# A change to a kernel

A Trainium2 kernel in raw Bass. Each change is traced through the code before it is run; then its result is given, and at the end why.

## The inputs

From the reference program:

~~~python
D_MODEL = 1024
BATCH = 1
SEQ = 512
DEPTH = 2
DEC_BATCH = 8
DEC_SEQ = 1
PAST_LEN = 2048
PAGE_SIZE = 128
N_MIXERS = 2
NSA_HEADS = 16
NSA_KV_HEADS = 4
HEAD_DIM = 64
NSA_GROUP = NSA_HEADS // NSA_KV_HEADS
NSA_Q = NSA_HEADS * HEAD_DIM
NSA_KV = NSA_KV_HEADS * HEAD_DIM
NSA_IN = NSA_Q + 6 * NSA_KV + 3 * NSA_HEADS
BLOCK = 64
TOP_BLOCKS = 16
N_LOCAL_BLOCKS = 2
WINDOW = 512
QUERY_BLOCK = 16
FORCE_SCORE = 1e4
HGRN_HEADS = 8
HGRN_DK = D_MODEL // HGRN_HEADS
HGRN_DV = D_MODEL // HGRN_HEADS
HGRN_CHUNK = 64
N_BUCKETS = 32
MAX_DISTANCE = 1024
D_FF = ((8 * D_MODEL + 3 * 256 - 1) // (3 * 256)) * 256
N_NSA = (DEPTH + 1) // 2
N_HGRN = DEPTH // 2
kernel_name = "nsa_hgrn2_hybrid_step"
_drawn_inputs = setup_inputs
def setup_inputs(seed: int = 0) -> dict:
    key = jax.random.key(seed)
    ks = jax.random.split(key, 24)
    n_pages = PAST_LEN // PAGE_SIZE
    n_used = DEC_BATCH * n_pages
    pool = n_used + (n_used + 3) // 4
    win_buf = min(WINDOW, PAST_LEN)
    nrm = jax.random.normal
    f32 = jnp.float32
    page_table = jax.random.permutation(ks[0], pool)[:n_used].reshape(DEC_BATCH, n_pages).astype(jnp.int32)
    return {
        "x_prompt": nrm(ks[1], (BATCH, SEQ, D_MODEL), f32),
        "x_sample": nrm(ks[2], (DEC_BATCH, DEC_SEQ, D_MODEL), f32),
        "cache_cmp_kv": nrm(ks[3], (N_NSA, pool, PAGE_SIZE, 2, NSA_KV_HEADS, HEAD_DIM), f32),
        "cache_slc_kv": nrm(ks[4], (N_NSA, pool, PAGE_SIZE, 2, NSA_KV_HEADS, HEAD_DIM), f32),
        "state_win_kv": nrm(ks[5], (N_NSA, DEC_BATCH, win_buf, 2, NSA_KV_HEADS, HEAD_DIM), f32),
        "state_hgrn": 0.5 * nrm(ks[6], (N_HGRN, DEC_BATCH, HGRN_HEADS, HGRN_DK, HGRN_DV), f32),
        "page_table": page_table,
        "norm_w": 1.0 + 0.05 * nrm(ks[7], (DEPTH, 4, D_MODEL), f32),
        "nsa_w_in": nrm(ks[8], (N_NSA, D_MODEL, NSA_IN), f32) * D_MODEL ** -0.5,
        "nsa_w_out": nrm(ks[9], (N_NSA, NSA_Q, D_MODEL), f32) * NSA_Q ** -0.5,
        "nsa_cmp_pe": 0.1 * nrm(ks[10], (N_NSA, 2, BLOCK, HEAD_DIM), f32),
        "nsa_cmp_w1": nrm(ks[11], (N_NSA, 2, BLOCK * HEAD_DIM, HEAD_DIM), f32) * (BLOCK * HEAD_DIM) ** -0.5,
        "nsa_cmp_w2": nrm(ks[12], (N_NSA, 2, HEAD_DIM, HEAD_DIM), f32) * HEAD_DIM ** -0.5,
        "rel_bias": 0.5 * nrm(ks[13], (N_BUCKETS, NSA_HEADS), f32),
        "hgrn_w_in": nrm(ks[14], (N_HGRN, D_MODEL, 4 * D_MODEL), f32) * D_MODEL ** -0.5,
        "hgrn_w_out": nrm(ks[15], (N_HGRN, D_MODEL, D_MODEL), f32) * D_MODEL ** -0.5,
        "hgrn_norm_w": 1.0 + 0.05 * nrm(ks[16], (N_HGRN, HGRN_DV), f32),
        "hgrn_lb_logits": nrm(ks[17], (DEPTH, HGRN_HEADS * HGRN_DK), f32),
        "ffn_w_gu": nrm(ks[18], (DEPTH, D_MODEL, 2 * D_FF), f32) * D_MODEL ** -0.5,
        "ffn_w_down": nrm(ks[19], (DEPTH, D_FF, D_MODEL), f32) * D_FF ** -0.5,
    }
def setup_inputs(seed=0):
    import zlib
    import numpy as np
    out = dict(_drawn_inputs(seed))
    spreads = {}
    factors = {}
    for name, (base, spread) in spreads.items():
        noise = np.random.default_rng([zlib.crc32(name.encode()), seed]).standard_normal(out[name].shape)
        drawn = base * np.exp(spread * noise) if base else spread * noise
        out[name] = __import__('jax').numpy.asarray(drawn.astype(out[name].dtype))
    for name, factor in factors.items():
        out[name] = (out[name] * factor).astype(out[name].dtype)
    return out
~~~

## The kernel

This version passes the check below. Parts that the changes do not touch are left out, as marked.

~~~python
import math
from contextlib import ExitStack
import numpy as np
import concourse.bass as bass
from concourse import mybir
F32 = mybir.dt.float32
F32R = mybir.dt.float32r
I32 = mybir.dt.int32
ALU = mybir.AluOpType
ACT = mybir.ActivationFunctionType
AX = mybir.AxisListType.X
P = 128
D_MODEL = 1024
KC = D_MODEL // P
SEQ = 512
NB = 8
# ... lines 17 to 19 left out
PAST = 2048
PAGES = PAST // P
POOL = 160
HEADS, KVH, HD = 16, 4, 64
# ... lines 24 to 28 left out
WIN = 512
# ... lines 30 to 60 left out
class Core:
    def __init__(self, nc, ctx):
        self.nc = nc
        sb = lambda n, s, d=F32: ctx.enter_context(nc.sbuf_tensor(n, s, d))
        sem = lambda n: ctx.enter_context(nc.semaphore(n))
# ... lines 66 to 80 left out
def pairs(ap):
# ... lines 82 to 104 left out
def linear(c, name, w, n_units, subs, kcs, src, evac, nxt, scale=None, beside=None, norm=None, early=None, late=None, work=None, unrolled=False, first=None, start=0, opening=None, behind=None):
    nc = c.nc
    tiles = n_units * subs
# ... lines 108 to 111 left out
    with ExitStack() as ctx:
        ps = first.ps if first is not None else \
            [ctx.enter_context(nc.psum_tensor(f"{name}_ps{j}", [P, 2, 512], F32)) for j in range(per)]
        if work is not None:
            work.use_banks(ps[2:4])
        wh, wl = first.ws if first is not None else \
            [ctx.enter_context(nc.sbuf_tensor(f"{name}_w_{n}", [P, 2, kcs * P], F32R)) for n in ("hi", "lo")]
        if cut_here:
            xh, xl = [ctx.enter_context(nc.sbuf_tensor(f"{name}_x_{n}", [P, kcs, T], F32R)) for n in ("hi", "lo")]
            x_hi, x_lo = [nc.alloc_semaphore(f"{name}_x_{n}_cut") for n in ("hi", "lo")]
# ... lines 122 to 125 left out
        if norm is not None:
            summed, inverse, rooted, scaled, squared, added, own_done = [nc.alloc_semaphore(f"{name}_{n}") for n in
# ... lines 128 to 189 left out
        def _(sp):
# ... lines 191 to 228 left out
        def _(act):
            def cut(i, s):
                act.wait_ge(c.loaded[s], i * 16 + 16 * base_load[s])
                slot_free(act, i, s)
                act.activation(wh[:, s % 2, 0:kcs * P], c.ring[:, s, 0:kcs * P], ACT.Copy).then_inc(c.hi_cut[s], 1)
            def cut_source():
                if post is not None:
                    root(1)
                for k in range(kcs):
# ... lines 238 to 241 left out
                    act.activation(xh[:, k, :], src[:, k, :], ACT.Copy,
                                   scale=1.0 if scale is None else scale[:, k:k + 1]).then_inc(x_hi, 1)
# ... lines 244 to 259 left out
        def _(dve):
# ... lines 261 to 280 left out
            def inverse_mean(sums):
                own.link(dve.tensor_scalar(pairs(c.rstd[:, :]), sums[:, :, 0:TH], 1.0 / D_MODEL, EPS, ALU.mult, ALU.add))
                dve.reciprocal(c.rstd[:, :], c.rstd[:, :]).then_inc(inverse, 1)
            def update(k):
# ... lines 285 to 288 left out
                if k % 2 == 0:
                    dve.wait_ge(scaled, k + 1)
                    dve.tensor_tensor(src[:, k, :], src[:, k, :], y[:, 0, :], ALU.add).then_inc(x_new[0], 1)
# ... lines 292 to 314 left out
        def _(pool):
            if opening is not None:
                opening.gpsimd(pool)
            if post is not None:
                for k in range(1, kcs, 2):
                    pool.wait_ge(scaled, k + 1)
                    pool.tensor_tensor(src[:, k, :], src[:, k, :], y[:, 1, :], ALU.add).then_inc(x_new[1], 1)
# ... lines 322 to 326 left out
        def _(pe):
# ... lines 328 to 399 left out
def evac_swiglu(c, Hh, Hl, a_t, g_t, sems):
    a_act, made, used = sems
    base_free = list(c.freed)
    def evac(eng, ps, j, i, ready):
        if j is None:
            if eng is c.nc.gpsimd:
                for m in range(2):
                    eng.sem_inc(used[m], 1)
# ... lines 408 to 431 left out
class Crossing:
    def __init__(self, c, name, Y, post_w, scale, xs, bank, sq, ssq, by_pool):
        sem = lambda n: c.nc.alloc_semaphore(f"{name}_{n}")
        self.c, self.Y, self.post_w, self.scale, self.xs = c, Y, post_w, scale, xs
        self.bank, self.sq, self.ssq, self.by_pool = bank, sq, ssq, by_pool
# ... lines 437 to 442 left out
    def add(self, pool, x, total, new):
        pool.wait_ge(self.squared, x + 1)
        pool.wait_ge(self.added, x + 1)
        pool.tensor_tensor(total, total, new, ALU.add).then_inc(self.added, 1)
# ... lines 447 to 450 left out
    def mean(self, dve, own, h):
        r = self.c.rstd[:, COLS[h]]
        own.link(dve.tensor_scalar(r, self.bank[:, h, 0:TH], 1.0 / D_MODEL, EPS, ALU.mult, ALU.add))
        dve.reciprocal(r, r).then_inc(self.inverse, 1)
# ... lines 455 to 474 left out
    def cut(self, act, h, k):
        t = COLS[h]
        act.wait_ge(self.x_new, h * KC + k + 1)
        act.activation(self.xs[0][:, k, t], self.c.X[:, k, t], ACT.Copy, scale=self.scale[:, k:k + 1]).then_inc(self.x_hi, 1)
# ... lines 479 to 488 left out
    def gather(self, pool, k):
        pool.wait_ge(self.x_squared, k + 1)
        total = self.ssq[:, COLS[0]]
        if k == 1:
            pool.wait_ge(self.summed, 1)
            pool.tensor_tensor(total, self.sq[:, 0, :], self.sq[:, 1, :], ALU.add).then_inc(self.x_added, 2)
        else:
            pool.wait_ge(self.x_added, k)
            pool.tensor_tensor(total, total, self.sq[:, k % 2, :], ALU.add).then_inc(self.x_added, 1)
# ... lines 498 to 507 left out
class Layer:
# ... lines 509 to 511 left out
    def __init__(self, c, name, w, nxt, post_w, scale, hidden, xs, ws, sq, ssq, ps, x_ready=None, out=None):
        nc = c.nc
        sem = lambda n: nc.alloc_semaphore(f"{name}_{n}")
# ... lines 515 to 599 left out
    def scalar(self, act):
        c, ps, Y, mid, end = self.c, self.ps, self.c.XW, self.mid, self.end
        def cut(n, slot, at=None, kcs=KC):
# ... lines 603 to 607 left out
            act.activation(self.w_hi[slot][:, 0:kcs * P], c.ring[:, s, 0:kcs * P], ACT.Copy).then_inc(c.hi_cut[s], 1)
        def out(n, half=None):
# ... lines 610 to 619 left out
            act.activation(y, src, ACT.Copy).then_inc(self.half_out if first else c.psum_free[j], 1)
        def down_out(u, half=None):
# ... lines 622 to 627 left out
            act.activation(y, src, ACT.Copy).then_inc(self.down_half_out if first else c.psum_free[j], 1)
        head, tail = slice(0, 2 * P), slice(2 * P, KC * P)
        act.wait_ge(c.loaded[0], 16 * self.loads[0])
        act.activation(self.w_hi[0][:, head], c.ring[:, 0, head], ACT.Copy).then_inc(self.first_hi, 1)
        for k in range(KC):
            act.activation(self.source[0][:, k, :], Y[:, k, :], ACT.Copy).then_inc(self.s_hi, 1)
            if k == 1:
                act.activation(self.w_hi[0][:, tail], c.ring[:, 0, tail], ACT.Copy).then_inc(c.hi_cut[0], 1)
# ... lines 636 to 706 left out
    def vector(self, dve):
# ... lines 708 to 710 left out
        def cut(n, slot, at=None, kcs=KC):
# ... lines 712 to 762 left out
        dve.reciprocal(c.rstd[:, :], c.rstd[:, :]).then_inc(mid.inverse, 1)
# ... lines 764 to 811 left out
    def gpsimd(self, pool):
        c, mid, end, ssq = self.c, self.mid, self.end, self.mid.ssq
        def mixed(n, half=None):
# ... lines 815 to 874 left out
        def gate_up(bank, slot, halves=(0, 1), first=None, each=None):
# ... lines 876 to 976 left out
CHUNKS = ((0, 16), (1, 16), (2, 11), (3, 11), (0, 10), (1, 16), (3, 16), (2, 11), (0, 11), (1, 10))
# ... lines 978 to 980 left out
    return sum(n for _, n in CHUNKS[:g])
# ... lines 982 to 985 left out
class Attention:
    def __init__(self, c, ctx, HT, kcT, vcS, arena):
# ... lines 988 to 993 left out
        self.T_bias = carve(self.rows_c, NB * 4 * P, 2, 2, SEQ)
        self.Vtok = carve(self.rows_c, NB * 4 * P + 4 * SEQ, TILES, 4 * P)
        self.qz = carve(HT[:, CK_U:CK_U + 4, :].rearrange("p u t -> p (u t)"), 0, 512)
        self.gT = sb("gT", [P, TILES, 48])
# ... lines 998 to 1000 left out
        self.bias = sb("sample_bias", [P, PAST + WIN + NBLK + 1])
# ... lines 1002 to 1005 left out
        self.bias_in = [nc.alloc_semaphore(f"bias_tiles{x}_loaded") for x in range(2)]
def load_bias_tiles(eng, d, at, u):
    src = bass.AP(d["bias_skew"].tensor, P - 1 + 2 * u * SKEW, [[HEADS * SKEW - 1, P], [SKEW, 2], [1, SEQ]])
    eng.dma_start(at.T_bias[:, u % 2], src).then_inc(at.bias_in[u % 2], 16)
class Opening:
    def __init__(self, c, d, tabs, oh, R, loaded, small, row_out):
        nc = c.nc
        sem = lambda n: nc.alloc_semaphore(f"opening_{n}")
# ... lines 1014 to 1036 left out
    def gpsimd(self, pool):
        c = self.c
        pool.memset(c.ones[:, :], 1.0).then_inc(self.ones_made, 1)
        for s in range(RING - 1):
            pool.sem_inc(c.psum_free[s], 1)
# ... lines 1042 to 1048 left out
    def rows(self, eng, bank):
# ... lines 1050 to 1059 left out
def compress(c, d, at, tabs, first_in, ring_in, w1, w1_in, kcBD, v_rep, skew_out, kv_saved):
# ... lines 1061 to 1065 left out
    with ExitStack() as ctx:
        sem = lambda n: nc.alloc_semaphore(f"cmp_{n}")
# ... lines 1068 to 1086 left out
        rows_in = [[sem(f"rows{s}_loaded_by_{q}") for s in range(4)] for q in ("sp", "pool")]
        chunk_done = [sem(f"rows{s}_products") for s in range(4)]
# ... lines 1089 to 1096 left out
        far_biased, far_out = sem("sample_bias"), sem("sample_bias_copied")
        scores, shifted, expd, probs, turned, turned_out, bd_done = [sem(n) for n in
# ... lines 1099 to 1102 left out
        rows = lambda g: flat[CHUNKS[g][0]].rearrange("p (g n) -> p g n", n=512)
# ... lines 1104 to 1123 left out
        def _(sp):
# ... lines 1125 to 1133 left out
            sp.dma_start(at.bias[0:N_BUCKETS + 1, :], d["onehot_sample"]).then_inc(far_onehots, 16)
# ... lines 1135 to 1142 left out
            sp.dma_start(at.slots[2], d["win_kv"][WIN_BANKS - 1]).then_inc(at.slot_in[2], 16)
# ... lines 1144 to 1153 left out
        def _(pool):
# ... lines 1155 to 1157 left out
        def _(pe):
            def chunk(g):
# ... lines 1160 to 1166 left out
                for t in range(TP):
                    for kv in range(2):
                        col = kv * 256 + t * 8
# ... lines 1170 to 1202 left out
            def turn_scores():
                pe.wait_ge(bias_out, 1)
                pe.wait_ge(tok_out, 2)
                for r in range(2):
# ... lines 1207 to 1209 left out
                    mm.then_inc(scores, 1)
# ... lines 1211 to 1253 left out
            mm.then_inc(turned, 1)
# ... lines 1255 to 1267 left out
        def _(act):
# ... lines 1269 to 1278 left out
            act.activation(pe_w[:, 0:1], b[1][:, PR:PR + 1], ACT.Copy).then_inc(pe_out, 1)
# ... lines 1280 to 1287 left out
            for r in range(2):
                act.wait_ge(score_rows, r + 1)
                act.activation(score_row[:, r, :], b[r][:, :], ACT.Copy).then_inc(score_rows_out, 1)
            act.wait_ge(shifted, 1)
            act.activation(S, S, ACT.Exp).then_inc(expd, 1)
            def far(j):
                first, n = FAR[j]
                act.wait_ge(far_biased, j + 1)
                act.activation(at.bias[:, first:first + n], b[4 + j % 2][:, 0:n], ACT.Copy).then_inc(far_out, 1)
# ... lines 1297 to 1304 left out
        def _(dve):
# ... lines 1306 to 1320 left out
            dve.sem_inc(pairs_ready, 1)
            dve.wait_ge(gates_turned, 1)
            dve.tensor_copy(at.gT[:, :, :], b[3][:, 0:192].rearrange("p (i n) -> p i n", i=TILES)).then_inc(gates_out, 1)
# ... lines 1324 to 1333 left out
            dve.sem_inc(bias_out, 1)
# ... lines 1335 to 1340 left out
            dve.sem_inc(kc_ready, 1)
            dve.wait_ge(second, 2)
            own.link(dve.tensor_copy(v_rep[:, :], b[1][:, 0:P]))
            dve.sem_inc(v_copied, 1)
# ... lines 1345 to 1351 left out
            for r in range(2):
                cols = slice(4 * r, 4 * r + 4)
                dve.wait_ge(scores, r + 1)
# ... lines 1355 to 1363 left out
            for g2 in range(2):
                dve.tensor_tensor(at.BDv[:, :, g2, :],
                                  v_rep[:, g2 * HD:(g2 + 1) * HD].unsqueeze(1).broadcast_to([P, 8, HD]),
                                  mask.rearrange("p (c g) -> p c g", g=2)[:, :, g2].unsqueeze(2)
                                  .broadcast_to([P, 8, HD]), ALU.mult).then_inc(bd_done, 1)
            dve.wait_ge(expd, 1)
# ... lines 1370 to 1372 left out
            own.link(dve.tensor_tensor(sm.rearrange("p (i h) -> p i h", i=TILES),
                                       sm.rearrange("p (i h) -> p i h", i=TILES), at.gT[:, :, 0:16], ALU.mult))
            dve.tensor_tensor(S, S, wide(sm), ALU.mult).then_inc(probs, 1)
            dve.wait_ge(turned, 1)
            dve.tensor_copy(at.PT[:, :], b[3][:, :]).then_inc(turned_out, 1)
            dve.wait_ge(kv_saved, 16 * GATE_U)
            own.link(dve.memset(at.qz, 0.0))
            for par in range(2):
                for g in range(GP):
                    for g2 in range(2):
                        rows_g = slice(g2 * HD, (g2 + 1) * HD)
                        first = par * 80 + g * 40 + g2
                        own(dve.tensor_scalar(at.qz[rows_g].rearrange("p (q x) -> p q x", q=4)[:, :, first:first + 7:2],
                                              c.XW[rows_g, g * REP:(g + 1) * REP, SEQ + par:T:2].rearrange("p r q -> p q r"),
                                              HD ** -0.5, None, ALU.mult))
            dve.wait_ge(second, 3)
            own(dve.tensor_copy(at.kcT[:, :], b[0][:, :]))
# ... lines 1390 to 1407 stand in the diff
    NI = 2 * HEADS // 2
    STEPS = 3 * NI
# ... lines 1410 to 1415 stand in the diff
        arena, ring = at.arena, at.ring_flat
        free = HT[:, CK_U:CK_U + 4, :].rearrange("p u t -> p (u t)")
        Sb = [[carve(arena, 4160 + (h * 2 + j) * SEQ, SEQ) for j in range(2)] for h in range(2)]
        E = [[carve(arena, 6208 + (h * 4 + j) * SEQ, SEQ) for j in range(4)] for h in range(2)]
        ET = [[carve(arena, 10304 + (h * 3 + j) * SEQ, SEQ) for j in range(3)] for h in range(2)]
        nm, rs, sc = [carve(arena, 13376 + j * 8 * NI, 8 * NI) for j in range(3)]
        qz, acc_w, O = at.qz, carve(free, 512, 512), carve(free, 1024, 2, 2 * P)
        cmpO, par_ident = carve(free, 1536, 2 * P), carve(free, 1792, 2, P)
        acc_s = HT[:, GATE_U, 0:512]
        Ss, Es = [[carve(ring, 4096 + (j * 2 + k) * P, P) for k in range(2)] for j in range(2)]
        Pcmp, gsum, bmaskT = carve(ring, 4608, 2, P), carve(ring, 4864, P), ring[0:NB, 4992:4992 + P]
        Sc, pc, pcg = [carve(ring, 5120 + j * NBLK, NBLK) for j in range(3)]
        score, drop = [carve(ring, 5216 + j * (NBLK + 1), NBLK + 1) for j in range(2)]
        bmask, top = carve(ring, 5290, NB), carve(ring, 5300, 8)
# ... lines 1430 to 1439 stand in the diff
        weighted, turned, turned_out, mixed = [[sem(f"{n}{h}") for h in range(2)] for n in
            ("weighted", "turned", "turned_out", "mixed")]
        merged, const_in = sem("merged"), sem("constants_loaded")
        blocks_scored, blocks_shifted, blocks_exp, blocks_ready, imp_made, imp_read, selected = [sem(f"blocks_{n}") for n in
            ("scored", "shifted", "exp", "probs", "importance", "importance_read", "selected")]
        s_scored, s_biased, s_exp, s_mixed, s_added, s_done, s_turned, s_own = [sem(f"sample_{n}") for n in
            ("scored", "biased", "exp", "mixed", "added", "summed", "turned", "chain")]
        k_patched, v_patched = sem("window_k_patched"), sem("window_v_patched")
        win_out = [sem(f"window_out{n}") for n in range(WIN_BANKS)]
        block = ctx.enter_context(nc.Block())
        def of(s):
            u, br, b = s // 6, s // 3 % 2, s % 3
            return u, br, STEP_TILES[b]
        def first_unit(s):
            return 8 * (s // 3) + (0, 4, 6)[s % 3]
        def units(s, h):
            _, _, tiles = of(s)
            k, col = first_unit(s) + h * len(tiles), 0
            for x, i in enumerate(tiles):
                w = (i + 1) * P
                yield k + x, i, col, w
# ... lines 1461 to 1467 stand in the diff
        window_of = lambda n: (n + WIN_BANKS - 1) % WIN_BANKS
        bias_at = lambda n: PAST + window_of(n) * P if n < WIN_BANKS else (n - WIN_BANKS) * P
        mixes_to = lambda n: order.index(TURN[n]) + 1
        def loads(n):
            return sum(16 if m < WIN_BANKS else 16 * NB for m in range(n + 1) if slot_of(m) == slot_of(n))
        @block.sync
        def _(sp):
            def load_bank(n):
                x = slot_of(n)
                if n < WIN_BANKS:
                    sp.dma_start(at.slots[x], d["win_kv"][window_of(n)]).then_inc(at.slot_in[x], 16)
                    return
                at_page = [b * PAGES + n - WIN_BANKS for b in range(NB)]
                pages = [sp.value_load(c.pages[0:1, j:j + 1], min_val=0, max_val=POOL - 1) for j in at_page]
                sp.wait_ge(s_mixed, mixes_to(n - SLOTS))
                if n - SLOTS < WIN_BANKS:
# ... lines 1484 to 1496 left out
            for n in range(WIN_BANKS):
                save_window(n)
            for n in range(WIN_BANKS, BANKS):
                load_bank(n)
            sp.wait_ge(s_mixed, BANKS + 1)
            for s in range(RING):
                load_tile(sp, c, d["nsa_w_out"], s, s, KC)
            sp.dma_start(c.X[:, :, :], d["x"]).then_inc(c.x_in, 16)
            for n in range(WIN_BANKS):
                sp.wait_ge(win_out[n], 16)
        @block.tensor
# ... lines 1508 to 1515 stand in the diff
                        mm = pe.matmul(score_bank(s, h)[:, col:col + w], c.XW[rows, u, i * P:(i + 1) * P],
                                       HT[rows, SK_U + 4 * br + u // REP, 0:w], start=True, stop=True)
                    mm.then_inc(scored, 1)
            def turn(s):
                n = bank_of.get(s)
                for h in range(2):
                    pe.wait_ge(weighted[h], s + 1)
                    if s:
                        pe.wait_ge(turned_out[h], s)
                    for j in range(width(s) // P):
                        mm = pe.transpose(ps_t[h][:, j * P:(j + 1) * P], E[h][s % 4][:, j * P:(j + 1) * P], c.ident[:, :])
                    if n is not None and h == 0:
                        pe.wait_ge(s_exp, n + 1)
                        mm = pe.transpose(ps_t[0][:, 3 * P:4 * P], Es[n % 2], c.ident[:, :])
                    if s == BLOCKS_TURN:
                        pe.wait_ge(blocks_ready, 2)
                        mm = pe.transpose(ps_t[h][:, 3 * P:4 * P], Pcmp[:, h], c.ident[:, :])
                    mm.then_inc(turned[h], 1)
            def mix(s):
                u, br, tiles = of(s)
                if s % 6 == 0:
                    if u:
                        pe.wait_ge(merged, u)
                    pe.matmul(ps_o[:, :], at.BDv[:, u].rearrange("p g n -> p (g n)"), at.PT[:, :], start=True, stop=False,
                              skip_group_check=True)
                for h in range(2):
                    pe.wait_ge(turned_out[h], s + 1)
                if s in bank_of:
                    sample_mix(bank_of[s], s)
                if s == BLOCKS_TURN:
                    blocks_mix(s)
                v = at.Vtok[:, :, :].rearrange("p j (b n) -> p j b n", b=2)[:, :, br]
                vcol = u // REP * P
                col = 0
                for i in tiles:
                    for j in range(i + 1):
                        for h in range(2):
                            mm = pe.matmul(ps_o[h * HD:(h + 1) * HD, i * P:(i + 1) * P],
                                           v[:, j, vcol + h * HD:vcol + (h + 1) * HD],
                                           ET[h][s % 3][:, col + j * P:col + (j + 1) * P], start=False,
                                           stop=s % 6 == 5 and j == i, skip_group_check=True)
                            if i == tiles[-1] and j == i:
                                mm.then_inc(mixed[h], 1)
                    col += (i + 1) * P
            def sample_products(out, n_cols, key):
                for par in range(2):
                    for g in range(GP):
                        for q in range(4):
                            first = q * P + par * 64 + g * 32
# ... lines 1565 to 1577 stand in the diff
                    pe.wait_ge(s_added, e)
                else:
                    pe.wait_ge(imp_read, 1)
            def sample_mix(n, s):
                values_free(s)
                if n == 0:
                    pe.wait_ge(v_patched, 16)
                for par in range(2):
                    for q in range(4):
                        mm = pe.matmul(ps_v[32 * q:32 * q + 32, par * 2 * P:(par + 1) * 2 * P],
                                       ET[0][s % 3][:, 3 * P + 32 * q:3 * P + 32 * q + 32], values(n, 2 * q + par),
                                       start=True, stop=True, skip_group_check=True)
                mm.then_inc(s_mixed, 1)
            def blocks_mix(s):
                values_free(s)
                for par in range(2):
                    pe.matmul(ps_v[:, 0:2 * P], ET[par][s % 3][:, 3 * P:4 * P],
                              at.vcS[:, :].rearrange("p (g x n) -> p x g n", g=GP, x=2)[:, par], start=par == 0, stop=par == 1,
                              skip_group_check=True)
                pe.matmul(ps_v[:, 2 * P:4 * P], bmaskT, at.Vnew[:, 0:2 * P], start=True, stop=True, skip_group_check=True)\
                  .then_inc(s_mixed, 1)
            def blocks_scores():
                sample_products(ps_v, NBLK, lambda b, g: at.kcT[:, b * PAGES * 4:(b + 1) * PAGES * 4]
# ... lines 1601 to 1665 stand in the diff
            pool.dma_start(at.slots[slot_of(0)][P - 1:P, :, 2 * P:4 * P], at.Vnew[:, 2 * P:4 * P]).then_inc(v_patched, 16)
            for s in range(STEPS):
                pool.wait_ge(scale_ready, s + 1)
                for h in range(2):
                    for k, i, col, w in units(s, h):
                        ins = pool.tensor_scalar(E[h][s % 4][:, col:col + w], E[h][s % 4][:, col:col + w], sc[:, k:k + 1], None,
                                                 ALU.mult)
                    ins.then_inc(weighted[h], 1)
# ... lines 1674 to 1680 stand in the diff
                if n == WIN_BANKS:
                    dve.wait_ge(selected, DROP_PARTS)
# ... lines 1683 to 1689 stand in the diff
                dve.wait_ge(s_mixed, e + 1)
                win = n < WIN_BANKS
                acc, l = (acc_w, total[:, 0:1]) if win else (acc_s, total[:, 1:2])
                dve.wait_ge(s_exp, n + 1)
                if n == 0:
                    own(dve.tensor_copy(l, rows_sum[:, 0:1]))
                    dve.tensor_copy(acc, ps_v[:, :]).then_inc(s_added, 1)
                else:
# ... lines 1698 to 1700 left out
                    own(dve.scalar_tensor_tensor(l, l, fade[:, n:n + 1], rows_sum[:, n:n + 1], ALU.mult, ALU.add))
                    dve.scalar_tensor_tensor(acc, acc, fade[:, n:n + 1], ps_v[:, :], ALU.mult, ALU.add).then_inc(s_added, 1)
# ... lines 1703 to 1709 left out
            def blocks_first():
                col = PAST + WIN
# ... lines 1712 to 1716 left out
            def blocks_second():
                dve.wait_ge(const_in, 64)
                dve.wait_ge(blocks_exp, 1)
                own.link(dve.reciprocal(cmp_sum[:, :], cmp_sum[:, :]))
                dve.tensor_scalar(pc, pc, cmp_sum[:, :], None, ALU.mult).then_inc(blocks_ready, 1)
                dve.wait_ge(blocks_ready, 1)
                own.link(dve.tensor_scalar(pcg, pc, at.gates[:, 0:1], None, ALU.mult))
                for par in range(2):
                    own(dve.tensor_tensor(Pcmp[:, par].rearrange("p (b n) -> p b n", b=NB),
                                          pcg[:, par:NBLK:2].unsqueeze(1).broadcast_to([P, NB, PAGES]),
                                          bmask.unsqueeze(2).broadcast_to([P, NB, PAGES]), ALU.mult))
                own.wait()
                dve.sem_inc(blocks_ready, 1)
# ... lines 1730 to 1739 left out
            def drop_blocks(part):
                n = NBLK // DROP_PARTS
                blocks = slice(part * n, (part + 1) * n)
                far = at.bias[:, 0:PAST].rearrange("p (n t) -> p n t", t=BLOCK)[:, blocks]
                dve.tensor_tensor(far, far, drop[:, blocks].unsqueeze(2).broadcast_to([P, n, BLOCK]), ALU.add)\
                   .then_inc(selected, 1)
            def patch_window():
                n = 0
# ... lines 1748 to 1801 stand in the diff
            for j, r in ((0, 2), (1, 1)):
                own(dve.tensor_tensor(total[:, j:j + 1], total[:, j:j + 1], at.gates[:, r:r + 1], ALU.mult))
            own.wait()
            own.link(dve.tensor_scalar(O.rearrange("p a n -> p (a n)"), acc_w, total[:, 0:1], None, ALU.mult))
            own.link(dve.scalar_tensor_tensor(O.rearrange("p a n -> p (a n)"), acc_s, total[:, 1:2],
                                              O.rearrange("p a n -> p (a n)"), ALU.mult, ALU.add))
            dve.tensor_tensor(O, O, cmpO.unsqueeze(1).broadcast_to([P, 2, 2 * P]), ALU.add).then_inc(s_done, 1)
            dve.wait_ge(s_turned, 1)
            for g2 in range(2):
                rows = slice(g2 * HD, (g2 + 1) * HD)
# ... lines 1812 to 1818 stand in the diff
        c.loads[s] += 1
class Recurrence:
    def __init__(self, c, ctx, d, gate, onw):
        nc = c.nc
        sb = lambda n, s, t=F32: ctx.enter_context(nc.sbuf_tensor(f"rec_{n}", s, t))
        sem = lambda n: nc.alloc_semaphore(f"rec_{n}")
        sems = lambda n: [sem(f"{n}{j}") for j in range(7)]
# ... lines 1826 to 1869 left out
        self.B0, self.B1, self.turns, self.O = [b[:, j, :] for b in pairs_of_banks for j in range(2)]
# ... lines 1871 to 1880 left out
        at = SEQ - 2 * SEQ // m
# ... lines 1882 to 1885 left out
    def evac(self, eng, ps, j, i, ready):
# ... lines 1887 to 1901 left out
        eng.tensor_tensor(pairs(dst), ps[j][:, :, 0:TH], pairs(c.rstd[:, :]), ALU.mult).then_inc(c.psum_free[j], 1)
# ... lines 1903 to 1938 left out
    def scalar(self, act, n):
# ... lines 1940 to 1942 left out
        if n == 1:
            act.wait_ge(self.lb_shifted, 1)
            act.activation(self.lg[:, :, :], self.lg[:, :, :], ACT.Exp).then_inc(self.lb_exp, 1)
        if phase == 0:
            if 0 <= hb < HH:
# ... lines 1948 to 1950 left out
                act.activation(self.vt[hb % 2][:, :], self.turns, ACT.Copy).then_inc(self.v_out, 1)
            if 0 <= hc < HH:
# ... lines 1953 to 1974 left out
                act.activation(self.kt[:, :], self.turns, ACT.Copy).then_inc(self.ke_out, 1)
# ... lines 1976 to 1979 left out
        if phase == 2:
# ... lines 1981 to 1993 left out
            if 0 <= hc < HH:
                act.wait_ge(self.out_made, hc + 1)
                act.activation(c.XW[:, hc, 0:SEQ], self.O, ACT.Copy).then_inc(self.out_copied, 1)
# ... lines 1997 to 2019 left out
        if n == 32:
# ... lines 2021 to 2023 left out
            act.activation(self.rms_parts[0][:, :], self.rms[:, :], ACT.Copy).then_inc(self.rms_hi, 1)
# ... lines 2025 to 2028 left out
    def pick_rows(self, act, h):
        act.wait_ge(self.s_out_made, h + 1)
        act.activation(self.c.XW[:, h, SEQ:T], self.turns[:, 2 * P:4 * P:32], ACT.Copy).then_inc(self.s_out_copied, 1)
# ... lines 2032 to 2154 left out
    def vector(self, dve, n):
# ... lines 2156 to 2161 left out
        if n == 32:
# ... lines 2163 to 2165 left out
            dve.reciprocal(r, r).then_inc(self.inverse, 1)
# ... lines 2167 to 2182 left out
        if phase == 1:
            if period < HH:
# ... lines 2185 to 2188 left out
                dve.tensor_scalar(f[:, 0:SEQ], f[:, 0:SEQ], om, lb, ALU.mult, ALU.add).then_inc(self.f_made, 1)
# ... lines 2190 to 2225 left out
        if phase == 2:
            self.raise_queries(dve, hb, 4)
            if 0 <= hc < HH:
# ... lines 2229 to 2235 left out
                dve.tensor_tensor(self.state[x][:, :, :], self.state[x][:, :, :], vb[:, :, :], ALU.add).then_inc(self.stepped, 1)
# ... lines 2237 to 2244 left out
        bank, K = (self.B0, self.B1)[x // 4], self.K[h % 2]
# ... lines 2246 to 2281 left out
        period, at = tile // HEAD_TILES, 2 * (tile % HEAD_TILES) + second
# ... lines 2283 to 2364 left out
def program(nc, d):
    with ExitStack() as top:
        c = Core(nc, top)
        c.pages = top.enter_context(nc.sbuf_tensor("pages", [1, NB * PAGES], I32))
        onw = top.enter_context(nc.sbuf_tensor("hgrn_norm_w", [P, 1], F32))
        loaded = top.enter_context(nc.semaphore("setup_loaded"))
        c.x_in = top.enter_context(nc.semaphore("x_reloaded"))
        c.XW = top.enter_context(nc.sbuf_tensor("mixer_out", [P, KC, T], F32))
        def layer(i, ctx, banks, w_mix, nxt, scale, x_ready=None, out=None):
# ... lines 2374 to 2382 left out
        with ExitStack() as nsa:
# ... lines 2384 to 2399 left out
            def spread_bias(sp, part):
# ... lines 2401 to 2403 left out
                sp.dma_start(d["bias_skew"][:, part * n:(part + 1) * n],
                             bass.AP(d["bias_scratch"].tensor, part * n * 1024, [[0, P], [1024, n], [1, SKEW]])).then_inc(skew_out, 16)
# ... lines 2406 to 2425 left out
            def store_last(sp, slot):
                pages, tiles = (((0, 2), (18, 19)), ((2, 3), (13, 14, 15)), ((5, 3), (16,)), ((8, 3), (17,)))[slot]
# ... lines 2428 to 2433 left out
            with nc.sbuf_tensor("nsa_in_sq", [P, 2, T], F32) as sq:
# ... lines 2435 to 2572 left out
~~~

## The check

Each version is built for the chip and then run in the instruction-level simulator with its race detector on. The run must end, and the outputs must be finite and agree with the reference within bounds. A version can fail by a data race, a semaphore race, a deadlock, NaN or inf, wrong values, a read of memory that it has not written, or a refusal by the build. The simulator fills memory that was never written with NaN and refuses most reads of bytes that still belong to an earlier tile.

## Change 1, to the kernel above

~~~diff
--- before.py
+++ after.py
@@ -1390,18 +1390,20 @@
             dve.wait_ge(second, 4)
             own.link(dve.tensor_copy(at.vcS[:, :], b[1][:, :]))
 STEP_TILES = ((0, 1), (2,), (3,))
-LAG_T, LAG_O = 3, 4
+PAIRS = 3 * HEADS // 2
 WIN_BANKS, SLC_BANKS = WIN // P, PAST // P
 BANKS = WIN_BANKS + SLC_BANKS
 BLOCKS_TURN = 4
 SLOTS = 4
 DROP_PARTS = 4
 def bank_turns():
-    turns = [0, 1, 3, 6]
-    for k in range(SLC_BANKS):
-        t = max(turns[-1] + 1, int(9 + 2.45 * k))
-        turns.append(t + (t % 3 == 2))
-    return turns
+    return [0, 1, 3, 6, 9, 12, 15, 16, 19, 21, 24, 27, 28, 31, 33, 36, 39, 40, 43, 45]
+def score_pairs(turns):
+    pairs = []
+    for t in reversed(turns):
+        p = (t + 1) // 2
+        pairs.append(min(p, pairs[-1] - 1) if pairs else p)
+    return pairs[::-1]
 def attention(c, d, at):
     nc = c.nc
     HT = at.HT
@@ -1410,6 +1412,7 @@
     TURN = bank_turns()
     bank_of = {t: n for n, t in enumerate(TURN)}
     order = sorted(TURN + [BLOCKS_TURN])
+    scored_in = {p: n for n, p in enumerate(score_pairs(TURN))}
     with ExitStack() as ctx:
         sem = lambda n: nc.alloc_semaphore(f"pa_{n}")
         sb = lambda n, s: ctx.enter_context(nc.sbuf_tensor(f"pa_{n}", s, F32))
@@ -1430,10 +1433,9 @@
         rows_nm, rows_sum, fade = [sb(f"sample_{n}", [P, BANKS]) for n in ("neg_max", "sums", "fade")]
         new_nm, cmp_nm, cmp_sum, weight = [sb(f"sample_{n}", [P, 1]) for n in ("new_neg_max", "cmp_neg_max", "cmp_sum", "weight")]
         total = sb("sample_total", [P, 2])
-        ps_s = [ctx.enter_context(nc.psum_tensor(f"pa_s{j}", [P, 512], F32)) for j in range(3)]
+        ps_s = [ctx.enter_context(nc.psum_tensor(f"pa_s{j}", [P, 512], F32)) for j in range(4)]
         ps_t = [ctx.enter_context(nc.psum_tensor(f"pa_t{h}", [P, 512], F32)) for h in range(2)]
         ps_o = ctx.enter_context(nc.psum_tensor("pa_o", [P, 512], F32))
-        ps_q = ctx.enter_context(nc.psum_tensor("pa_sample_scores", [P, 512], F32))
         ps_v = ctx.enter_context(nc.psum_tensor("pa_sample_values", [P, 512], F32))
         scored, biased, expd, inverted, scale_ready, waited = [sem(n) for n in
             ("scores", "biased", "exp", "inverse_sums", "scale_ready", "waited")]
@@ -1461,7 +1463,10 @@
                 col += w
         def width(s):
             return sum((i + 1) * P for i in of(s)[2])
-        score_bank = lambda s, h: ps_s[(2 * s + h) % 3]
+        score_bank = lambda s, h: ps_s[(2 * s + h) % 4]
+        beside_step = lambda p: 2 * p if 2 * p % 3 != 2 else 2 * p + 1
+        sample_bank = lambda p: score_bank(beside_step(p), 0)[:, 3 * P:4 * P]
+        sample_of_step = {beside_step(p): n for p, n in scored_in.items()}
         slot_of = lambda n: (n + 2) % SLOTS
         keys = lambda n, b, g: at.slots[slot_of(n)][:, b, g * P:(g + 1) * P]
         values = lambda n, b: at.slots[slot_of(n)][:, b, 2 * P:4 * P]
@@ -1508,8 +1513,10 @@
         def _(pe):
             def scores(s):
                 u, br, tiles = of(s)
-                if s:
-                    pe.wait_ge(biased, first_unit(s - 1) + len(of(s - 1)[2]))
+                if s >= 2:
+                    pe.wait_ge(biased, first_unit(s - 1))
+                if s - 2 in sample_of_step:
+                    pe.wait_ge(s_biased, sample_of_step[s - 2] + 1)
                 for h in range(2):
                     rows = slice(h * HD, (h + 1) * HD)
                     for _, i, col, w in units(s, h):
@@ -1565,13 +1572,13 @@
                             mm = pe.matmul(out[32 * q:32 * q + 32, 0:n_cols], qz[:, first:first + 32], key(2 * q + par, g),
                                            start=par == 0 and g == 0, stop=par == 1 and g == 1, skip_group_check=True)
                 return mm
-            def sample_scores(n):
+            def sample_scores(n, p):
+                s = beside_step(p)
+                pe.wait_ge(biased, first_unit(s) + len(of(s)[2]))
                 pe.wait_ge(at.slot_in[slot_of(n)], loads(n))
                 if n == 0:
                     pe.wait_ge(k_patched, 1)
-                if n:
-                    pe.wait_ge(s_biased, n)
-                sample_products(ps_q, P, lambda b, g: keys(n, b, g)).then_inc(s_scored, 1)
+                sample_products(sample_bank(p), P, lambda b, g: keys(n, b, g)).then_inc(s_scored, 1)
             def values_free(s):
                 e = order.index(s)
                 if e:
@@ -1601,65 +1608,76 @@
                                 .rearrange("p (n x) -> p n x", x=4)[:, :, 2 * g:2 * g + 2])
                 sample_products(ps_v[:, NBLK:NBLK + 1], 1, lambda b, g: HT[:, SK_U + g, SEQ + b:SEQ + b + 1])\
                     .then_inc(blocks_scored, 1)
-            for s in range(STEPS + LAG_O):
-                if s < STEPS:
-                    scores(s)
-                if s == 0:
+            for p in range(PAIRS + 2):
+                for s in (2 * p, 2 * p + 1):
+                    if s < STEPS:
+                        scores(s)
+                if p == 0:
                     blocks_scores()
-                if s == 3:
+                if p == 1:
                     pe.wait_ge(const_in, 64)
                     pe.wait_ge(blocks_ready, 1)
                     pe.matmul(ps_v[:, 64:64 + NBLK], gsum, pc, start=True, stop=True).then_inc(imp_made, 1)
-                if 0 <= s - LAG_T < STEPS:
-                    turn(s - LAG_T)
-                if s - 1 in bank_of:
-                    sample_scores(bank_of[s - 1])
-                if s >= LAG_O:
-                    mix(s - LAG_O)
+                if p >= 2:
+                    turn(2 * p - 3)
+                    mix(2 * p - 4)
+                if p in scored_in:
+                    sample_scores(scored_in[p], p)
+                if p >= 2:
+                    mix(2 * p - 3)
+                if p >= 1 and 2 * p - 2 < STEPS:
+                    turn(2 * p - 2)
             pe.wait_ge(s_done, 1)
             for g in range(GP):
                 for par in range(2):
-                    mm = pe.matmul(ps_q[:, g * P:(g + 1) * P], O[:, par, g * P:(g + 1) * P], par_ident[:, par, :],
+                    mm = pe.matmul(ps_s[0][:, g * P:(g + 1) * P], O[:, par, g * P:(g + 1) * P], par_ident[:, par, :],
                                    start=par == 0, stop=par == 1)
             mm.then_inc(s_turned, 1)
         @block.scalar
         def _(act):
-            for s in range(STEPS + LAG_O + 1):
-                m = s - LAG_O
+            def exponentials(s, h):
+                for k, i, col, w in units(s, h):
+                    act.wait_ge(biased, k + 1)
+                    act.activation(E[h][s % 4][:, col:col + w], Sb[h][s % 2][:, col:col + w], ACT.Exp,
+                                   bias=nm[:, k:k + 1], scale=-1.0, accum_out=rs[:, k:k + 1]).then_inc(expd, 1)
+            def turned_copy(t):
+                w = 512 if t == BLOCKS_TURN else width(t)
+                act.wait_ge(turned[1], t + 1)
+                if t >= 3:
+                    act.wait_ge(mixed[1], t - 2)
+                act.activation(ET[1][t % 3][:, 0:w], ps_t[1][:, 0:w], ACT.Copy).then_inc(turned_out[1], 1)
+            def sample_exponentials(n):
+                act.wait_ge(s_biased, n + 1)
+                if n:
+                    before = rows_nm[:, n - 1:n] if n != WIN_BANKS else new_nm[:, :]
+                    act.activation(fade[:, n:n + 1], before, ACT.Exp, bias=rows_nm[:, n:n + 1], scale=-1.0)
+                if n >= 2:
+                    act.wait_ge(turned[0], TURN[n - 2] + 1)
+                act.activation(Es[n % 2], Ss[n % 2], ACT.Exp, bias=rows_nm[:, n:n + 1], scale=-1.0,
+                               accum_out=rows_sum[:, n:n + 1]).then_inc(s_exp, 1)
+            for p in range(PAIRS + 3):
+                m = 2 * p - 4
                 if m > 0 and m % 6 == 0:
                     act.wait_ge(mixed[1], m)
                     act.activation(c.XW[:, m // 6 - 1, 0:SEQ], ps_o[:, :], ACT.Copy).then_inc(merged, 1)
-                if s % 6 == 1 and s // 6 + 1 < 8:
-                    act.wait_ge(biased, first_unit(s - 1))
-                    load_bias_tiles(act, d, at, s // 6 + 1)
-                if s < STEPS:
+                if 0 <= m < STEPS:
+                    turned_copy(m)
+                if 2 * p < STEPS:
+                    exponentials(2 * p, 0)
+                if 1 <= 2 * p - 3 < STEPS:
+                    turned_copy(2 * p - 3)
+                if 2 * p < STEPS:
+                    exponentials(2 * p, 1)
                     for h in range(2):
-                        if s >= 4:
-                            act.wait_ge(turned[h], s - 3)
-                        for k, i, col, w in units(s, h):
-                            act.wait_ge(biased, k + 1)
-                            act.activation(E[h][s % 4][:, col:col + w], Sb[h][s % 2][:, col:col + w], ACT.Exp,
-                                           bias=nm[:, k:k + 1], scale=-1.0, accum_out=rs[:, k:k + 1]).then_inc(expd, 1)
-                t = s - LAG_T
-                if 0 <= t < STEPS:
-                    w = 512 if t == BLOCKS_TURN else width(t)
-                    act.wait_ge(turned[1], t + 1)
-                    if t >= 3:
-                        act.wait_ge(mixed[1], t - 2)
-                    act.activation(ET[1][t % 3][:, 0:w], ps_t[1][:, 0:w], ACT.Copy).then_inc(turned_out[1], 1)
-                if s == 1:
+                        exponentials(2 * p + 1, h)
+                    for s in (2 * p, 2 * p + 1):
+                        if s % 6 == 1 and s // 6 + 1 < 8:
+                            load_bias_tiles(act, d, at, s // 6 + 1)
+                if p == 0:
                     act.wait_ge(blocks_shifted, 1)
                     act.activation(pc, Sc, ACT.Exp, bias=cmp_nm[:, :], scale=-1.0, accum_out=cmp_sum[:, :]).then_inc(blocks_exp, 1)
-                if s - 2 in bank_of:
-                    n = bank_of[s - 2]
-                    act.wait_ge(s_biased, n + 1)
-                    if n:
-                        before = rows_nm[:, n - 1:n] if n != WIN_BANKS else new_nm[:, :]
-                        act.activation(fade[:, n:n + 1], before, ACT.Exp, bias=rows_nm[:, n:n + 1], scale=-1.0)
-                    if n >= 2:
-                        act.wait_ge(turned[0], TURN[n - 2] + 1)
-                    act.activation(Es[n % 2], Ss[n % 2], ACT.Exp, bias=rows_nm[:, n:n + 1], scale=-1.0,
-                                   accum_out=rows_sum[:, n:n + 1]).then_inc(s_exp, 1)
+                if p in scored_in:
+                    sample_exponentials(scored_in[p])
         @block.gpsimd
         def _(pool):
             pool.wait_ge(at.slot_in[slot_of(0)], loads(0))
@@ -1674,7 +1692,7 @@
         @block.vector
         def _(dve):
             own = Seq(dve, s_own)
-            def sample_bias(n):
+            def sample_bias(n, p):
                 dve.wait_ge(s_scored, n + 1)
                 if n >= 2:
                     dve.wait_ge(s_exp, n - 1)
@@ -1683,7 +1701,7 @@
                 start = 3e38 if n == 0 else new_nm[:, :] if n == WIN_BANKS else rows_nm[:, n - 1:n]
                 if n:
                     dve.wait_ge(s_biased, n)
-                dve.tensor_tensor_reduce(Ss[n % 2], ps_q[:, 0:P], at.bias[:, bias_at(n):bias_at(n) + P], -1.0, start,
+                dve.tensor_tensor_reduce(Ss[n % 2], sample_bank(p), at.bias[:, bias_at(n):bias_at(n) + P], -1.0, start,
                                          ALU.add, ALU.min, rows_nm[:, n:n + 1]).then_inc(s_biased, 1)
             def add(n, s):
                 e = order.index(s)
@@ -1748,54 +1766,67 @@
                 dve.wait_ge(at.slot_in[slot_of(n)], loads(n))
                 dve.tensor_copy(at.slots[slot_of(n)][:, :, 0:2 * P].rearrange("p b (g t) -> p b g t", g=GP)[:, :, :, P - 1],
                                 HT[:, WK_U:WK_U + 2, SEQ:T].rearrange("p g b -> p b g")).then_inc(k_patched, 1)
-            for s in range(STEPS + LAG_O + 1):
-                if s < STEPS:
-                    u, br, _ = of(s)
-                    if s % 6 == 0:
-                        dve.wait_ge(at.bias_in[u % 2], 16 * (u // 2 + 1))
-                    for h in range(2):
-                        dve.wait_ge(scored, 2 * s + h + 1)
-                        if s >= 2:
-                            dve.wait_ge(expd, first_unit(s - 2) + (h + 1) * len(of(s - 2)[2]))
-                        for k, i, col, w in units(s, h):
-                            dve.sem_inc(waited, 1)
-                            dve.tensor_tensor_reduce(Sb[h][s % 2][:, col:col + w], score_bank(s, h)[:, col:col + w],
-                                                     at.T_bias[:, u % 2, h, SEQ - w:SEQ], -(HD ** -0.5), 3e38, ALU.add, ALU.min,
-                                                     nm[:, k:k + 1]).then_inc(biased, 1)
-                t = s - 1
-                if 0 <= t < STEPS:
-                    u, br, tiles = of(t)
-                    k, n = first_unit(t), len(tiles)
-                    dve.wait_ge(expd, k + 2 * n)
-                    dve.reciprocal(sc[:, k:k + 2 * n], rs[:, k:k + 2 * n]).then_inc(inverted, 1)
-                    g = at.gT[:, tiles[0]:tiles[0] + n, 16 * (br + 1) + 2 * u:16 * (br + 1) + 2 * u + 2].rearrange("p i g -> p g i")
-                    o = sc[:, k:k + 2 * n].rearrange("p (g i) -> p g i", g=2)
-                    dve.wait_ge(inverted, t + 1)
-                    dve.tensor_tensor(o, o, g, ALU.mult).then_inc(scale_ready, 1)
-                t = s - LAG_O - 1
+            def bias_scores(s):
+                u = of(s)[0]
+                if s % 6 == 0:
+                    dve.wait_ge(at.bias_in[u % 2], 16 * (u // 2 + 1))
+                for h in range(2):
+                    dve.wait_ge(scored, 2 * s + h + 1)
+                    if s >= 2:
+                        dve.wait_ge(expd, first_unit(s - 2) + (h + 1) * len(of(s - 2)[2]))
+                    for k, i, col, w in units(s, h):
+                        dve.sem_inc(waited, 1)
+                        dve.tensor_tensor_reduce(Sb[h][s % 2][:, col:col + w], score_bank(s, h)[:, col:col + w],
+                                                 at.T_bias[:, u % 2, h, SEQ - w:SEQ], -(HD ** -0.5), 3e38, ALU.add, ALU.min,
+                                                 nm[:, k:k + 1]).then_inc(biased, 1)
+            def scales(t):
+                u, br, tiles = of(t)
+                k, n = first_unit(t), len(tiles)
+                dve.wait_ge(expd, k + 2 * n)
+                dve.reciprocal(sc[:, k:k + 2 * n], rs[:, k:k + 2 * n]).then_inc(inverted, 1)
+                g = at.gT[:, tiles[0]:tiles[0] + n, 16 * (br + 1) + 2 * u:16 * (br + 1) + 2 * u + 2].rearrange("p i g -> p g i")
+                o = sc[:, k:k + 2 * n].rearrange("p (g i) -> p g i", g=2)
+                dve.wait_ge(inverted, t + 1)
+                dve.tensor_tensor(o, o, g, ALU.mult).then_inc(scale_ready, 1)
+            def add_step(t):
                 if t in bank_of:
                     add(bank_of[t], t)
                 if t == BLOCKS_TURN:
                     add_blocks(t)
-                t = s - LAG_T
-                if 0 <= t < STEPS:
-                    w = 512 if t in bank_of or t == BLOCKS_TURN else width(t)
-                    dve.wait_ge(turned[0], t + 1)
-                    if t >= 3:
-                        dve.wait_ge(mixed[0], t - 2)
-                    dve.tensor_copy(ET[0][t % 3][:, 0:w], ps_t[0][:, 0:w]).then_inc(turned_out[0], 1)
-                if s == 0:
+            def turned_copy(t):
+                w = 512 if t in bank_of or t == BLOCKS_TURN else width(t)
+                dve.wait_ge(turned[0], t + 1)
+                if t >= 3:
+                    dve.wait_ge(mixed[0], t - 2)
+                dve.tensor_copy(ET[0][t % 3][:, 0:w], ps_t[0][:, 0:w]).then_inc(turned_out[0], 1)
+            for p in range(PAIRS + 3):
+                if 0 <= 2 * p - 4 < STEPS:
+                    turned_copy(2 * p - 4)
+                if p == 1:
+                    blocks_second()
+                if 2 * p < STEPS:
+                    bias_scores(2 * p)
+                    bias_scores(2 * p + 1)
+                if p == 0:
                     blocks_first()
-                if s == 2:
-                    blocks_second()
-                if s == 3:
+                    patch_window()
+                if p == 2:
                     blocks_third()
-                if 4 <= s < 4 + DROP_PARTS:
-                    drop_blocks(s - 4)
-                if s == 0:
-                    patch_window()
-                if s - 1 in bank_of:
-                    sample_bias(bank_of[s - 1])
+                if 1 <= 2 * p - 3 < STEPS:
+                    turned_copy(2 * p - 3)
+                if 2 * p < STEPS:
+                    scales(2 * p)
+                if 0 <= 2 * p - 4 < STEPS:
+                    add_step(2 * p - 4)
+                if p in scored_in:
+                    sample_bias(scored_in[p], p)
+                if 2 * p < STEPS:
+                    scales(2 * p + 1)
+                if 0 <= 2 * p - 3 < STEPS:
+                    add_step(2 * p - 3)
+                if p == 2:
+                    for part in range(DROP_PARTS):
+                        drop_blocks(part)
             dve.wait_ge(s_added, BANKS + 1)
             own.wait()
             own.link(dve.reciprocal(total[:, :], total[:, :]))
@@ -1812,7 +1843,7 @@
                 for g in range(GP):
                     first = g * 8 + g2
                     own(dve.tensor_copy(c.XW[rows, g * REP:(g + 1) * REP, SEQ:T],
-                                        ps_q[rows, g * P:(g + 1) * P].rearrange("p (b h) -> p b h", b=NB)[:, :, first:first + 7:2]
+                                        ps_s[0][rows, g * P:(g + 1) * P].rearrange("p (b h) -> p b h", b=NB)[:, :, first:first + 7:2]
                                         .rearrange("p b r -> p r b")))
             own.wait()
     for s in range(RING):
~~~

### Trace

1. The hunks, in order.
- Constants: `LAG_T, LAG_O` go; `PAIRS = 24`; `bank_turns` becomes a fixed list; `score_pairs` is new.
- `scored_in` maps a pair to a bank.
- PSUM: `ps_s` grows from 3 to 4 banks and `ps_q` goes.
- `score_bank` is mod 4; `beside_step`, `sample_bank` (columns 384:512) and `sample_of_step` are new.
- PE `scores`: waits on `biased` and `s_biased`.
- PE `sample_scores(n, p)`: new wait on `biased`, new destination.
- PE loop: by pairs. The final transposes go to `ps_s[0]`.
- ACT loop: by pairs. The `turned[h]` wait before E and the `biased` wait before `load_bias_tiles` go.
- DVE `sample_bias` reads `sample_bank(p)`; the DVE loop goes by pairs; the final copy reads `ps_s[0]`.

2. Tables. The raw pairs `(t+1)//2` are 0,1,2,3,5,6,8,8,10,11,12,14,14,16,17,18,20,20,22,23. The backward `min` yields 0,1,2,3,5,6,7,8,10,11,12,13,14,16,17,18,19,20,22,23: twenty distinct pairs, increasing with n. The turns mod 3 are 0 or 1 only, and 4 (`BLOCKS_TURN`) is not among them, so each of those steps has width 384 and `ps_t[0][:, 3P:4P]` is free. `order` has 21 entries, matching `BANKS + 1`.

3. PSUM space: 4 + 2 (`ps_t`) + `ps_o` + `ps_v` = 8 banks, as many as exist.

4. Can `sample_bank` overlap scores? `beside_step(p)`: p=0 gives 0; p=1 (2%3==2) gives 3; p=2 gives 4; p=23 gives 46 (46%3==1). It never has residue 2, so the score columns end at 384 and 384:512 is free. Even steps use banks 0 and 1, odd steps 2 and 3. The sample lands in the h=0 bank. `start=True` clears the bits of the whole bank, as the Trainium skill's PSUM page says, but the score groups there are finished. Does DVE still read that bank? `pe.wait_ge(biased, first_unit(s) + len(of(s)[2]))` covers every h=0 unit; p=0 gives 0+2. Closed, and PE row-tile writes into that bank are likewise complete.

5. Reuse by `scores(s)`. It needs step s-2 read: `biased >= first_unit(s-1)` is exactly all units of steps up to s-2. For s=2 it is 4, the four units of step 0. The sample is guarded by `s_biased >= sample_of_step[s-2] + 1`. At s=5, step 3 carries bank 1, so the wait is 2, met by `sample_bias(1)` in DVE pair 1. At s=0 and 1 the four banks are distinct. Closed.

6. Loss of the `turned[h]` wait in ACT. `exponentials(2p, 0)` overwrites the E slot of step 2p-4. `turned_copy(m)` just before it waits `turned[1] >= 2p-3`. In `turn` the h=0 transposes are issued before the h=1 ones, and the tensor engine page states that matmuls complete in program order, so E[0] is read too. `exponentials(2p+1, h)` overwrites the slot of step 2p-3 and follows `turned_copy(2p-3)`, which waits `turned[1] >= 2p-2`. At p=2: slots 0 and 1, turns 0 and 1 waited. At p=1 steps 2 and 3 use fresh slots. The pool's scaling precedes `turn` through `weighted`. Closed.

7. Loss of the `biased` wait before the bias tile DMA. The load at s=6k+1 writes `T_bias[(k+1)%2]`, last read by unit k-1, up to step 6k-1. ACT has already passed `act.wait_ge(biased, k + 1)` for the units of step 6k+1 as separate waits in front of the DMA, a stronger value than the old one. Loads run for units 1 to 7 at s=1..37; DVE needs unit k+1 three pairs later. Closed, provided the wait holds the sequencer as a separate `wait_ge`, which is how it is written.

8. Main chain in a middle pair p.
- PE: scores 2p, 2p+1; turn 2p-3; mix 2p-4; sample; mix 2p-3; turn 2p-2.
- ACT: merge; copy 2p-4; exp(2p,0); copy 2p-3; exp(2p,1), exp(2p+1); sample exp.
- DVE: copy 2p-4; bias 2p, 2p+1; copy 2p-3; scales 2p; add 2p-4; sample bias; scales 2p+1; add 2p-3.

`turn(2p-3)` needs `weighted` 2p-2, from scales(2p-3) in pair p-1, and `turned_out` 2p-3, from the copy of 2p-4, whose turn is the last PE work of pair p-1. `mix(2p-3)` needs the copy of 2p-3, behind bias(2p+1), whose scores are already issued. `turn(2p-2)` needs scales(2p-2), from pair p-1. The copies' `mixed >= t-2` values are met in earlier pairs or earlier in the queue. Scales(2p) needs exp(2p,1), behind the copy of 2p-3. No cycle.

9. Sample chain. Add(2p-4) stands before `sample_bias(p)` on DVE, but mix(2p-4) stands before `sample_scores` on PE. Add(2p-3) stands after, matching mix(2p-3). `values_free` needs only earlier adds, and at mix(0) `imp_read`. `turn(t)` needs `s_exp`: odd t turns in pair (t+3)/2 and is scored by (t+1)/2; even t turns in t/2+1 and is scored by t/2; the shifted banks are earlier. Closed.

10. Double buffers `Ss`, `Es`. `sample_exponentials(n)` waits for TURN[n-2]: n=2, p=2: turn 0 in pair 1. n=8, p=10: turn 15 in pair 9. n=10, p=12: turn 19 in pair 11. n=18, p=22: turn 39 in pair 21. None is later than p. `Ss` is guarded by `s_exp >= n-1`. Closed.

11. Page slots. `load_bank(n)` waits for mix of TURN[n-4], which must precede `sample_scores(n)` on PE. n=7, p=8: mix 6 in pair 5. n=10, p=12: mix 15 in pair 9. n=14, p=17: mix 24 in pair 14. n=16, p=19: mix 28 in pair 16. n=19, p=23: mix 36 in pair 20. Closed; the slot's keys are read before its own mix because `turn` needs `s_exp`.

12. Block path. Pair 0: `blocks_scores`, then `blocks_first` and `patch_window`, before `sample_scores(0)` needs `k_patched`. ACT's exponential in pair 0 feeds `blocks_second` at the head of DVE pair 1; PE in pair 1 needs `blocks_ready` 1 and makes the importance. DVE pair 2 runs `blocks_third` before `turned_copy(1)` and add(0). Mix(0) in PE pair 2 waits `imp_read`, which `blocks_third` is taken to raise (its body is left out); it hangs on nothing printed that comes later. `turn(4)` is in pair 3, after `blocks_ready` 2. `drop_blocks` has four parts in pair 2; bank 4's `selected >= 4` comes in pair 5. Between `blocks_third` and `drop_blocks` DVE passes its own `inverted` waits. Samples 0 to 3 read `at.bias` from PAST on, disjoint from the drop. Closed on printed lines.

13. Ends. PE pair 24: turn 45, mix 44 and 45, turn 46; pair 25: turn 47, mix 46 and 47. ACT and DVE copy 44 to 47 in pairs 24 and 25. The merge at m=48 (p=26) waits `mixed[1] >= 48`. Merge at m waits mix m-1 of pair p-1; `mix(m)` then waits `merged`. The final `ps_s[0]` writes follow `s_done`, after every DVE read of that bank, and DVE reads after `s_turned`. Closed.

14. Nothing traced fails. The riskiest new access is the sample product inside a score bank, closed by the `biased` wait in `sample_scores` and the `s_biased` wait in `scores`. The next is E without its own `turned[0]` wait, closed by `turned[1]` and PE order. The remaining doubt is the bodies left out around the block path. The forecast is a pass.

Verdict before the run: it passes the check (chance of passing: 85 in 100).

### Result

The version passed the check. It also gave the right result on a Trainium2 chip.

## Why change 1 passed

A near version failed with a data race:

~~~text
PsumBankConflict: PSUM bank conflict (core 0): DVE READ(pa_s2) and the earlier PE WRITE(pa_s2) both use PSUM bank 2, partitions 0-31, and nothing orders them: the earlier instruction is PE instruction #1875 and engine DVE is only synchronized with PE instructions through #1859.
Prior Instruction I-6242 :  PE Matmult out=[dt.float32@pa_s2_set+384:[[512, 32], [1, 128]]] in=[dt.float32@arena_set+640:[[16384, 128], [1, 128]], dt.float32@HT_set+96:[[6760, 128], [1, 32]]] start_tensor_calc=False stop_tensor_calc=True tile_size=(128, 32) tile_position=(0, 0) 
[cut]
~~~

From that version to this one:

~~~diff
--- before.py
+++ after.py
@@ -1465,5 +1465,5 @@
             return sum((i + 1) * P for i in of(s)[2])
         score_bank = lambda s, h: ps_s[(2 * s + h) % 4]
-        beside_step = lambda p: 2 * p + 1 if (2 * p + 1) % 3 != 2 else 2 * p
+        beside_step = lambda p: 2 * p if 2 * p % 3 != 2 else 2 * p + 1
         sample_bank = lambda p: score_bank(beside_step(p), 0)[:, 3 * P:4 * P]
         sample_of_step = {beside_step(p): n for p, n in scored_in.items()}
@@ -1573,9 +1573,11 @@
                                            start=par == 0 and g == 0, stop=par == 1 and g == 1, skip_group_check=True)
                 return mm
-            def sample_scores(n, out):
+            def sample_scores(n, p):
+                s = beside_step(p)
+                pe.wait_ge(biased, first_unit(s) + len(of(s)[2]))
                 pe.wait_ge(at.slot_in[slot_of(n)], loads(n))
                 if n == 0:
                     pe.wait_ge(k_patched, 1)
-                sample_products(out, P, lambda b, g: keys(n, b, g)).then_inc(s_scored, 1)
+                sample_products(sample_bank(p), P, lambda b, g: keys(n, b, g)).then_inc(s_scored, 1)
             def values_free(s):
                 e = order.index(s)
@@ -1621,5 +1623,5 @@
                     mix(2 * p - 4)
                 if p in scored_in:
-                    sample_scores(scored_in[p], sample_bank(p))
+                    sample_scores(scored_in[p], p)
                 if p >= 2:
                     mix(2 * p - 3)
@@ -1655,10 +1657,10 @@
                                accum_out=rows_sum[:, n:n + 1]).then_inc(s_exp, 1)
             for p in range(PAIRS + 3):
-                if 0 <= 2 * p - 4 < STEPS:
-                    turned_copy(2 * p - 4)
-                if (2 * p - 4) % 6 == 2 and 2 * p - 4 > 2:
-                    m = 2 * p - 6
+                m = 2 * p - 4
+                if m > 0 and m % 6 == 0:
                     act.wait_ge(mixed[1], m)
                     act.activation(c.XW[:, m // 6 - 1, 0:SEQ], ps_o[:, :], ACT.Copy).then_inc(merged, 1)
+                if 0 <= m < STEPS:
+                    turned_copy(m)
                 if 2 * p < STEPS:
                     exponentials(2 * p, 0)
~~~

The riskiest new access is the sample product, which now lands in columns `[:, 3 * P:4 * P]` of a score bank. The columns are free, but the bank is not until DVE has read the scores. The line that makes it safe is `pe.wait_ge(biased, first_unit(s) + len(of(s)[2]))` in `sample_scores`. It counts every h=0 unit of step s, and those are the only scores in `score_bank(s, 0)`. In the other direction, `pe.wait_ge(s_biased, sample_of_step[s - 2] + 1)` holds later scores until the sample has been read.

The near version lacked the first wait. Its `beside_step` normally chose the odd step 2p+1, whose h=0 bank is (2s) % 4 = 2, the `pa_s2` of the message. The PE write is at offset 384 with `[1, 128]`, which is the sample region. `HT_set+96` with partitions 0-31 fits q=0, par=1, g=1, a closing product. The message names the DVE side only as a read of `pa_s2`; it is likely the `tensor_tensor_reduce` of `bias_scores`, since `sample_bias` waits for `s_scored`.

The rule is bank × 32-partition quadrant, not address. It comes from the message and from the Trainium skill's PSUM page, which measures such collisions even at disjoint columns.

The trace in hindsight. The forecast was right. Step 4 decided it: it tied the shared bank to the `biased` wait, with 0+2 units at p=0, and showed that step residue 2 never occurs. Step 5 closed the reverse direction. The recounts agree: twenty distinct pairs; 4 + 2 + 1 + 1 = 8 banks; `turned` and mix pairs in steps 10 and 11; the tail in step 13. One detail in step 8 is false: it places `scales(2p-3)` in pair p-1, but the DVE loop runs `scales(2 * p + 1)` in pair p, so `scales(2p-3)` belongs to pair p-2. That is earlier still, so the step's conclusion stands. Step 12 rested partly on left-out bodies, where `blocks_third` "is taken to raise" `imp_read`. The pass settles that doubt for the simulator, and the stated correct chip run shows a right result there.

To carry over. When a change places a second product in unused columns of a PSUM bank that another engine still reads, check for a wait on that reader covering the whole bank and quadrant before the new write, and one on the new product's reader before the bank is reused.
